# A change to a kernel

A Trainium2 kernel in raw Bass. Each change is traced through the code before it is run; then its result is given, and at the end why.

## The inputs

From the reference program:

~~~python
D_MODEL = 1024
BATCH = 1
SEQ = 256
DEPTH = 2
GRID_W = 64
CTX_LEN = 256
HEAD_DIM = 64
MIX_WIDTH = 1024
N_MOD = 9
FFN_HIDDEN = 2816
NORM_EPS = 1e-6
FOURIER_GROUPS = 4
FOURIER_WIDTH = FOURIER_GROUPS * HEAD_DIM
GLA_HEADS = 6
GLA_DK = 64
GLA_DV = 128
GLA_GATE_RANK = 16
GLA_TAU = 16.0
GLA_CHUNK = 64
CONV_GROUPS = 4
CONV_WIDTH = CONV_GROUPS * HEAD_DIM
CONV_TAPS = 3
DIFF_HEADS = 6
DIFF_DV = 2 * HEAD_DIM
Q_BLOCK = 128
ROPE_THETA = 10000.0
ROPE_AXIS_DIM = HEAD_DIM // 2
N_EVEN = (DEPTH + 1) // 2
N_ODD = DEPTH // 2
EVEN_SPLITS = (FOURIER_WIDTH, GLA_HEADS * GLA_DK, GLA_HEADS * GLA_DK, GLA_HEADS * GLA_DV, GLA_HEADS * GLA_DV, GLA_GATE_RANK, GLA_GATE_RANK)
EVEN_IN = sum(EVEN_SPLITS)
ODD_SPLITS = (CONV_WIDTH, CONV_WIDTH, CONV_WIDTH, DIFF_HEADS * 2 * HEAD_DIM, DIFF_HEADS * 2 * HEAD_DIM, DIFF_HEADS * DIFF_DV)
ODD_IN = sum(ODD_SPLITS)
N_MIXERS = 2
RET_QK_DIM = 256
RET_HEADS = D_MODEL // RET_QK_DIM
RET_V_DIM = 2 * RET_QK_DIM
RET_CHUNK = 128
def setup_inputs(seed=0):
    out = dict(first_inputs(seed))
    for name, value in second_inputs(seed + 1).items():
        if name != "x":
            out[name + "_2"] = value
    return out
def setup_inputs(seed=0):
    import zlib
    import numpy as np
    out = dict(_drawn_inputs(seed))
    spreads = {}
    factors = {'ada_b': 2.928,
     'norm_ffn1': 4.454,
     'norm_ffn2': 4.954,
     'gla_gate_b': 6.765,
     'gla_norm': 5.666,
     'conv_b': 187.438,
     'lambda_q1': 8.0,
     'lambda_k1': 8.0,
     'lambda_q2': 3.47,
     'diff_norm': 25.463,
     'rel_bias_2': 5.267}
    for name, (base, spread) in spreads.items():
        noise = np.random.default_rng([zlib.crc32(name.encode()), seed]).standard_normal(out[name].shape)
        drawn = base * np.exp(spread * noise) if base else spread * noise
        out[name] = jnp.asarray(drawn.astype(out[name].dtype))
    for name, factor in factors.items():
        out[name] = (out[name] * factor).astype(out[name].dtype)
    return out
~~~

## The kernel

This version passes the check below. Parts that the changes do not touch are left out, as marked.

~~~python
import math
from contextlib import ExitStack
import numpy as np
import concourse.bass as bass
from concourse import mybir
P = 128
F32 = mybir.dt.float32
F32R = mybir.dt.float32r
ALU = mybir.AluOpType
ACT = mybir.ActivationFunctionType
AX = mybir.AxisListType.X
D = 1024
KC = D // P
T = 256
# ... lines 15 to 18 left out
EPS_RMS = 1e-6
# ... lines 20 to 26 left out
ATT_HEADS, ATT_GROUPS = 16, 3
# ... lines 28 to 47 left out
        self.name, self.sem, self.step, self.value, self.at = name, sem, step, 0, {}
# ... lines 49 to 51 left out
    def then_inc(self, signal, *events):
        signal.value += signal.step
        for event in events:
            assert self.ins is None or signal.at[event] == signal.value, (signal.name, event)
            assert self.ins is not None or event not in signal.at, (signal.name, event)
            signal.at[event] = signal.value
        if self.ins is not None:
            self.ins.then_inc(signal.sem, signal.step)
# ... lines 60 to 65 left out
    def wait_ge(self, signal, event):
        if self.eng is None:
            return
        n = signal.at[event]
        if n > self.waited.get(signal.name, 0):
            self.eng.wait_ge(signal.sem, n)
            self.waited[signal.name] = n
# ... lines 73 to 76 left out
    def activation(self, out, in_, func, scale=1.0, bias=0.0, accum=None):
        if accum is None:
            return Issued(self.eng and self.eng.activation(out, in_, func, bias=bias, scale=scale))
        return Issued(self.eng and self.eng.activation(out, in_, func, bias=bias, scale=scale, accum_out=accum))
    def tensor_tensor(self, out, a, b, op):
        return Issued(self.eng and self.eng.tensor_tensor(out, a, b, op))
    def tensor_scalar(self, out, a, s1, op0, s2=None, op1=None):
        if s2 is None:
            return Issued(self.eng and self.eng.tensor_scalar(out, a, s1, None, op0))
        return Issued(self.eng and self.eng.tensor_scalar(out, a, s1, s2, op0, op1))
    def scalar_tensor_tensor(self, out, a, s, b, op0, op1):
        return Issued(self.eng and self.eng.scalar_tensor_tensor(out, a, s, b, op0, op1))
# ... lines 89 to 100 left out
    def bank(self, name, signal, event, hold=False, of=None):
        if of is not None:
            b = of[self.turns.get(of, 0) % len(of)]
            self.turns[of] = self.turns.get(of, 0) + 1
        else:
            while self.turn in self.holds:
                self.turn = (self.turn + 1) % 8
            b = self.turn
            self.turn = (b + 1) % 8
        if hold:
            self.holds.add(b)
        if b in self.used:
            self.wait_ge(*self.used[b])
        self.used[b] = (signal, event)
        self.k.bank_at[name] = b
        return self.k.psum[b]
# ... lines 117 to 120 left out
        self.tag, self.hi, self.lo = tag, hi, lo
class Unit:
    pass
class Kernel:
    def small(self, name, a=0, b=None):
        s, e = SMALL_AT[name]
        return self.small_t[:, s + a:(e if b is None else s + b)]
    def mod(self, layer, part):
        at = (layer * MODS + part) * KC
        return self.mod_t[:, at:at + KC, :]
    def place(self, name, at, shape, dtype=F32):
# ... lines 132 to 135 left out
    def out_of(self, name):
        return self.psum[self.bank_at[name]]
# ... lines 138 to 141 left out
def take(e, name, w, k0, kn, c0, cn, split=True, book=False, summed=False):
# ... lines 143 to 146 left out
        u.name, u.index, u.kn, u.cn, u.split, u.summed = name, len(k.stream), kn, cn, split, summed
# ... lines 148 to 179 left out
def act_split(e, name, ahead=2):
    k = e.k
    end = min(k.units[name].turn + ahead + 1, len(k.split))
    while e.splits < end:
        u = k.split[e.splits]
        e.wait_ge(k.raw_in[u.slot], u.index)
        if u.turn >= NSPLIT:
            e.wait_ge(k.product, k.split[u.turn - NSPLIT].last)
        e.activation(u.hi_flat, u.raw_flat, ACT.Copy).then_inc(k.w_hi, u.index)
        e.splits += 1
def dve_split(e, name, ahead=2):
    k = e.k
    end = min(k.units[name].turn + ahead + 1, len(k.split))
    while e.splits < end:
        u = k.split[e.splits]
        e.wait_ge(k.w_hi, u.index)
        e.tensor_tensor(u.lo_flat, u.raw_flat, u.hi_flat.bitcast(F32), ALU.subtract).then_inc(k.w_lo, u.index)
        e.splits += 1
# ... lines 198 to 204 left out
def project(e, u, c, x, n, bank, ks=range(KC), k0=0, start=True, stop=True):
    for kk in ks:
# ... lines 207 to 221 left out
    for kk in order[1:]:
        if kk in aside:
# ... lines 224 to 233 left out
    for kk in range(KC):
# ... lines 235 to 240 left out
        bank = e.bank(names[q], *taken[q])
# ... lines 242 to 252 left out
    at = FOLDED.index(part)
# ... lines 254 to 262 left out
    layer, at = divmod(part, MODS)
    u = take(e, ("ada", part, c), k.io["ada_w"][layer], 0, KC, at * D + c * 256, 256, split=False)
    e.wait_ge(k.scalar, "cs")
    bank = e.bank(("ada", part), k.scalar, ("ada", part), hold=True) if c == 0 else k.out_of(("ada", part))
    for kk in range(KC):
# ... lines 268 to 285 left out
    bank = e.bank(("fold", part), k.vector, ("mod", part))
# ... lines 287 to 300 left out
def act_rows(e, part):
    k = e.k
    e.wait_ge(k.product, rows_free(part))
    e.activation(k.ada_rows[:, rows_buffer(part), :], k.out_of(("ada", part))[:, 0:256], ACT.Copy).then_inc(
# ... lines 305 to 320 left out
def dve_mod(e, part):
    k = e.k
    at = part * KC
    e.wait_ge(k.product, ("fold", part))
    e.wait_ge(k.load("small"), "small")
    bias = k.small("ada_b", at, at + KC).rearrange("p (c j o) -> p j c o", j=2, o=1).broadcast_to([P, 2, 4, 2])
    e.tensor_tensor(k.mod_t[:, at:at + KC, :].rearrange("p (c j) r -> p j c r", j=2),
                    k.out_of(("fold", part))[:, 0:16].rearrange("p (j c r) -> p j c r", j=2, c=4), bias,
                    ALU.add).then_inc(k.vector, ("mod", part))
# ... lines 330 to 342 left out
    layer, at = divmod(part, MODS)
# ... lines 344 to 352 left out
        bank = e.bank(("ada", part), k.scalar, ("ada", part), hold=True) if h == 0 else k.out_of(("ada", part))
# ... lines 354 to 383 left out
        for kk in range(4):
# ... lines 385 to 418 left out
def act_square(e, nid, kk, n, done):
# ... lines 420 to 422 left out
    if kk == 0:
        if nid:
            e.wait_ge(k.product, ("stat", nid - 1))
        e.activation(k.acc[:, 0:n], k.hT[:, 0, 0:n], ACT.Square).then_inc(k.scalar, ("square", nid, 0))
# ... lines 427 to 429 left out
    e.activation(k.sq[:, kk % 2, 0:n], k.hT[:, kk, 0:n], ACT.Square).then_inc(k.scalar, ("square", nid, kk))
def pool_square_sum(e, nid, n):
    k = e.k
    for kk in range(1, KC - 1):
# ... lines 434 to 436 left out
        e.tensor_tensor(k.acc[:, 0:n], k.acc[:, 0:n], k.sq[:, kk % 2, 0:n], ALU.add).then_inc(k.pooled, ("sum", nid, kk))
# ... lines 438 to 443 left out
def act_std(e, name, ncol, width, eps, stat, done):
    k = e.k
    e.wait_ge(k.product, done)
    e.activation(k.rs[:, 0:ncol], stat[:, 0:ncol], ACT.Sqrt, scale=1.0 / width,
                 bias=k.eps[:, 0:1] if eps == EPS_RMS else k.eps[:, 1:2]).then_inc(k.scalar, ("std", name))
# ... lines 449 to 461 left out
    bank = e.bank("spare", None, None)
# ... lines 463 to 465 left out
def pe_rms_rows(e, nid, n, taken):
# ... lines 467 to 483 left out
    rows = e.bank(("rows", nid), *taken, hold=True)
# ... lines 485 to 487 left out
        take(e, name, w, 0, KC, c0, 256, book=True)
# ... lines 489 to 496 left out
def act_prenorm(e, nid, n, layer, part, first):
# ... lines 498 to 501 left out
    for kk in range(KC):
        for c in range(n // T):
            cs = slice(c * T, (c + 1) * T)
            e.wait_ge(k.vector, ("scaled", nid, kk, c))
# ... lines 506 to 513 left out
def dve_prenorm(e, nid, n, layer, part, gain, first):
# ... lines 515 to 521 left out
    e.scalar_tensor_tensor(k.coef[:, :, :], k.mod(layer, part + 1), 1.0, g, ALU.add, ALU.mult).then_inc(
# ... lines 523 to 525 left out
    rows = k.out_of(("rows", nid))
    def scaled(kk):
# ... lines 528 to 536 left out
    for kk in range(KC):
        if 0 < kk < KC - 1:
            scaled(kk + 1)
        for c in range(n // T):
            cs = slice(c * T, (c + 1) * T)
            e.wait_ge(k.scalar, ("part", nid, kk, c))
            ins = e.scalar_tensor_tensor(k.x.lo[:, kk, cs], k.tmp[:, kk % 2, cs], k.mod(layer, part)[:, kk, c:c + 1],
                                         k.x.hi[:, kk, cs].bitcast(F32), ALU.add, ALU.subtract)
        ins.then_inc(k.vector, (("x", nid), "lo", kk))
        if kk == 0:
            scaled(1)
        if kk == 1:
            dve_split(e, first, ahead=1)
def dve_gate(e, stage, layer, part, factor):
# ... lines 551 to 554 left out
    e.tensor_scalar(k.gate[:, :, :], k.mod(layer, part), factor, ALU.mult).then_inc(k.vector, ("gate", stage))
def dve_gated(e, stage, half, kk, name, done, n):
    k = e.k
    bank = k.out_of(name)
    e.wait_ge(k.product, done)
    e.wait_ge(k.vector, ("gate", stage))
    for c in range(n // T):
        cs = slice(c * T, (c + 1) * T)
        ins = e.scalar_tensor_tensor(k.hT[:, kk, cs], bank[:, cs], k.gate[:, kk, c:c + 1], k.hT[:, kk, cs],
                                     ALU.mult, ALU.add)
    ins.then_inc(k.vector, ("h", stage, half, kk))
NORMED_BY = {"c0": 0, "att_out": 1, "c1": 2}
def dve_residual(e, stage, half, kk, name, done, first):
    k = e.k
    bank = k.out_of(name)
# ... lines 570 to 576 stand in the diff
        ins = e.tensor_tensor(k.hT[:, kk, 0:T], k.hT[:, kk, 0:T], bank[:, 0:T], ALU.add)
    ins.then_inc(k.vector, ("h", stage, half, kk))
def pool_sum(e, stage, which):
    k = e.k
    for kk in range(KC - 1):
        e.wait_ge(k.vector, ("h", stage, 1, kk))
        if kk:
            e.wait_ge(k.pooled, ("total", which, kk - 1))
            e.tensor_tensor(k.acc[:, 0:T], k.acc[:, 0:T], k.hT[:, kk, 0:T], ALU.add).then_inc(
                k.pooled, ("total", which, kk))
            e.wait_ge(k.scalar, ("square", "ln", which, kk))
            if kk > 1:
                e.wait_ge(k.pooled, ("spread", which, kk - 1))
            e.tensor_tensor(k.spread, k.spread, k.sq[:, kk % 2, 0:T], ALU.add).then_inc(k.pooled, ("spread", which, kk))
        else:
            e.tensor_copy(k.acc[:, 0:T], k.hT[:, 0, 0:T]).then_inc(k.pooled, ("total", which, 0))
# ... lines 593 to 627 left out
def act_ffn(e, f, n, between, gate, after):
# ... lines 629 to 634 left out
    def hid_hi(half, j0, j, q):
# ... lines 636 to 639 left out
        e.activation(hid.hi[:, j - j0 + q, 0:n], k.tmp[:, q, 0:n], ACT.Copy).then_inc(k.scalar, (hid.tag, "hi", j - j0 + q))
    for half, (j0, jn) in enumerate(HALVES):
        for j in range(j0, j0 + jn, 2):
            act_split(e, (f, "in", j, 0))
# ... lines 644 to 647 left out
            else:
                silu(j, 0)
                silu(j, 1)
                act_split(e, (f, "in", j, 1))
# ... lines 652 to 656 left out
        for c in range(KC // 2):
            act_split(e, (f, "out", half, c, 0))
            act_split(e, (f, "out", half, c, 1))
            after(e, half, 2 * c)
            after(e, half, 2 * c + 1)
            between(e)
def dve_ffn(e, f, n, ahead, between, gate, update):
    k, e.ada_owed = e.k, True
    def gated(half, j0, j, q):
        hid = hidden(k, (f, half))
# ... lines 667 to 673 stand in the diff
        e.tensor_tensor(k.tmp[:, q, 0:n], k.out_of(in_name(f, j, 1, q))[:, 0:n], k.sg[:, q, 0:n], ALU.mult).then_inc(
            k.vector, (f, "gated", j, q))
        e.wait_ge(k.scalar, (hid.tag, "hi", j - j0 + q))
        e.tensor_tensor(hid.lo[:, j - j0 + q, 0:n], k.tmp[:, q, 0:n], hid.hi[:, j - j0 + q, 0:n].bitcast(F32),
                        ALU.subtract).then_inc(k.vector, (hid.tag, "lo", j - j0 + q))
    for half, (j0, jn) in enumerate(HALVES):
        for j in range(j0, j0 + jn, 2):
            dve_split(e, (f, "in", j, 0))
            if j:
                dve_split(e, (f, "in", j, 1))
            ahead(e)
# ... lines 685 to 689 left out
        for c in range(KC // 2):
            dve_split(e, (f, "out", half, c, 0))
            dve_split(e, (f, "out", half, c, 1))
            ahead(e)
# ... lines 694 to 705 left out
def over_tiles(e, s, cols, split, out, between):
# ... lines 707 to 719 left out
def act_mix_out(e, s, between, after):
    e.ada_owed = True
    over_tiles(e, s, MIX_COLS, act_split, lambda i, name: after(e, 1, i), between)
def dve_mix_out(e, s, between, update):
    e.ada_owed = True
    over_tiles(e, s, MIX_COLS, dve_split, lambda i, name: update(e, 1, i, name, name), between)
# ... lines 726 to 736 left out
def act_deep_out(e, s, after):
    for c in range(KC // 2):
        act_split(e, (s, c, 0))
        act_split(e, (s, c, KC))
        after(e, 1, 2 * c)
        after(e, 1, 2 * c + 1)
def dve_deep_out(e, s, update):
    for c in range(KC // 2):
        dve_split(e, (s, c, 0))
        dve_split(e, (s, c, KC))
# ... lines 747 to 757 stand in the diff
    e.wait_ge(k.pooled, "mean")
    for tb in range(TB):
        e.matmul(means[:, tb:tb + 1], k.acc[:, tokens[tb]], k.mean[:, 0:1], tb == 0, False, loose=True)
    e.wait_ge(k.pooled, ("spread", which, KC - 2))
    for tb in range(TB):
        e.matmul(stat[:, tb:tb + 1], k.spread[:, tokens[tb]], k.mean[:, 0:1], tb == 0, False, loose=True)
    e.wait_ge(k.vector, ("h", LN_STAGES[which], 1, KC - 1))
    for tb in range(TB):
        mm = e.matmul(means[:, tb:tb + 1], k.hT[:, KC - 1, tokens[tb]], k.mean[:, 0:1], False, True, loose=True)
    mm.then_inc(k.product, ("mean_column", which))
    e.wait_ge(k.scalar, ("square", "ln", which, KC - 1))
    for tb in range(TB):
        mm = e.matmul(stat[:, tb:tb + 1], k.sq[:, (KC - 1) % 2, tokens[tb]], k.mean[:, 0:1], False, True, loose=True)
    mm.then_inc(k.product, ("square_column", which))
    e.matmul(bank[:, 0:T], k.mean, k.acc[:, 0:T], True, False)
    e.matmul(bank[:, 0:T], k.mean, k.hT[:, KC - 1, 0:T], False, True).then_inc(k.product, ("mean", which))
    pe_rows(e, TB, [rows[:, tb * P:(tb + 1) * P] for tb in range(TB)])
# ... lines 775 to 777 left out
def act_ln_square(e, which, kk):
# ... lines 779 to 786 left out
    out = k.sq[:, kk % 2, 0:T] if kk else k.spread
    e.activation(out, k.hT[:, kk, 0:T], ACT.Square).then_inc(k.scalar, ("square", "ln", which, kk))
def act_layer_norm(e, which, split=True):
    k = e.k
    e.wait_ge(k.product, ("mean_column", which))
    e.activation(k.rs[:, 0:TB], k.out_of(("ln_means", which))[:, 0:TB], ACT.Square).then_inc(k.scalar, ("mean_squared", which))
    e.wait_ge(k.vector, ("clamped", which))
# ... lines 794 to 808 stand in the diff
    e.wait_ge(k.product, ("square_column", which))
    e.wait_ge(k.scalar, ("mean_squared", which))
    e.tensor_tensor(k.rs[:, 2:2 + TB], stat[:, 0:TB], k.rs[:, 0:TB], ALU.subtract).then_inc(k.vector, ("varied", which))
    e.wait_ge(k.vector, ("varied", which))
    e.tensor_scalar(k.rs[:, 4:4 + TB], k.rs[:, 2:2 + TB], 0.0, ALU.max).then_inc(k.vector, ("clamped", which))
    dve_diags(e, ("ln", which), TB, k.rs[:, 6:6 + TB])
    rows = k.out_of(("ln_rows", which))
# ... lines 816 to 852 stand in the diff
    return ap.rearrange("p (a b) -> p a b", b=1)
class Even:
    def __init__(self, k):
        n = 2 * T
        self.gw = k.place("gla_gw", MID, [P, 2, 384])
        self.qd = k.place("gla_qd", MID + 4096, [P, 3, 2, n])
        self.zf = k.place("gla_zf", MID + 16384, [P, 4, 256])
# ... lines 860 to 869 left out
        self.att = [two[:, 0, :, :], two[:, 1, :, :], self.kd[:, 1, :, :]]
# ... lines 871 to 883 left out
        at = 64 * (par ^ hl)
# ... lines 885 to 910 left out
    bank = e.bank("even_g", k.scalar, "zg")
# ... lines 912 to 940 left out
        bank = e.bank(("gates", m, d), k.vector, ("biased", m, d))
        e.matmul(bank[:, :], t.gw[96:128, d, m * P:(m + 1) * P], t.zg[96:128, :], True, True).then_inc(
            k.product, ("gates", m, d))
def pe_fourier(e, t, c):
    k = e.k
    bank = e.bank(("four_d", c), k.scalar, ("four_y", c))
    for s in range(2):
        along = e.bank(("four_t", 2 * c + s), k.scalar, ("four_a", 2 * c + s))
        e.wait_ge(k.load("four_t"), "four_t")
        e.wait_ge(k.vector, ("rows", 0, 3))
# ... lines 951 to 959 left out
def pe_pair_inside(e, t, m):
    k = e.k
    for d in range(2):
        bank = e.bank(("keys", m, d), k.scalar, ("ksn", m, d))
# ... lines 964 to 978 left out
    e.wait_ge(k.vector, ("rows", 1536, 3))
# ... lines 980 to 1013 left out
def pe_pair_turn(e, t, m):
    k = e.k
    for hd in (2 * m, 2 * m + 1):
        bank = e.bank(("gla_turn", hd), k.vector, ("gla_y", hd), of=EVEN_HEADS)
        e.wait_ge(k.vector, ("normed", "gla", hd))
# ... lines 1019 to 1029 left out
def act_even(e):
    k, n = e.k, 2 * T
    t = Even(k)
    def qk(i, name):
        e.wait_ge(k.product, name)
        dst = t.qd[:, i, 1, :] if i < 3 else t.kd[:, i - 3, 1, :]
        e.activation(dst, k.out_of(name)[:, :], ACT.Copy, scale=GLA_DK ** -0.5 if i < 3 else 1.0).then_inc(k.scalar, ("qk", i))
# ... lines 1037 to 1039 left out
    e.activation(t.zg[96:128, :], k.out_of("even_g")[96:128, :], ACT.Copy).then_inc(k.scalar, "zg")
# ... lines 1041 to 1070 left out
def act_gates(e, t, m):
# ... lines 1072 to 1076 left out
    for d in range(2):
        l = t.ks[:, m, d, :]
        e.wait_ge(k.scalar, ("gate_exp", m, d))
        e.activation(l, l, ACT.Ln, bias=k.one[:, 0:1]).then_inc(k.scalar, ("gate_ln", m, d))
# ... lines 1081 to 1095 left out
def act_keys(e, t, m):
    k = e.k
    for d in range(2):
        e.wait_ge(k.product, ("keys", m, d))
        e.activation(t.ks[:, m, d, :], k.out_of(("keys", m, d))[:, :], ACT.Copy).then_inc(k.scalar, ("ksn", m, d))
def act_fourier(e, t, c):
    k = e.k
    for s in range(2):
# ... lines 1104 to 1107 left out
        e.activation(t.fa[:, s, :], k.out_of(("four_t", i))[:, :], ACT.Copy).then_inc(k.scalar, ("four_a", i))
    e.wait_ge(k.product, ("four_d", 2 * c + 1))
    e.activation(t.out.hi[:, c, :], k.out_of(("four_d", c))[:, :], ACT.Copy).then_inc(k.scalar, (("mix", 0), "hi", c))
    e.activation(t.fy[:, c, :], k.out_of(("four_d", c))[:, :], ACT.Copy).then_inc(k.scalar, ("four_y", c))
def act_spreads(e, t, m):
    k = e.k
    for hd in (2 * m, 2 * m + 1):
# ... lines 1115 to 1121 left out
        e.activation(k.rs[:, 4 * hd:4 * hd + 4], k.rs[:, 4 * hd:4 * hd + 4], ACT.Sqrt, scale=1.0 / GLA_DV,
                     bias=k.eps[:, 0:1]).then_inc(k.scalar, ("gla_std", hd))
def act_high(e, t, m):
    k = e.k
    for hd in (2 * m, 2 * m + 1):
        e.wait_ge(k.vector, ("gla_y", hd))
        e.activation(t.out.hi[:, 2 + hd, :], t.r[:, hd, :], ACT.Copy).then_inc(k.scalar, (("mix", 0), "hi", 2 + hd))
def dve_even(e):
# ... lines 1130 to 1133 left out
    for i, c0 in enumerate(EVEN_ROWS):
        dve_split(e, ("even", c0))
        at = c0 - 1024
        for tb in range(4):
            e.wait_ge(k.product, ("even", c0, tb))
            dst = t.v[:, tb, at:at + 256] if c0 else t.zf[:, tb, :]
            e.tensor_copy(dst, k.out_of(("even", c0, tb))[:, 0:256]).then_inc(k.vector, ("rows", c0, tb))
# ... lines 1141 to 1156 left out
    for c in range(2):
        e.wait_ge(k.scalar, ("four_y", c))
        e.wait_ge(k.product, ("four_t", 3))
        e.tensor_tensor(t.out.lo[:, c, :], t.fy[:, c, :], t.out.hi[:, c, :].bitcast(F32), ALU.subtract).then_inc(
# ... lines 1161 to 1168 left out
def dve_gates(e, t, m):
    k = e.k
    for d in range(2):
# ... lines 1172 to 1175 left out
        e.tensor_scalar(t.temp(m, d), k.out_of(("gates", m, d))[:, :], k.small("gate_b", d * 3 + m, d * 3 + m + 1),
                        ALU.add).then_inc(k.vector, ("biased", m, d))
# ... lines 1178 to 1181 left out
def dve_log_gates(e, t, m):
    k = e.k
    for d in range(2):
        e.wait_ge(k.scalar, ("gate_ln", m, d))
        e.scalar_tensor_tensor(t.temp(m, d), t.temp(m, d), 0.0, t.ks[:, m, d, :], ALU.min, ALU.subtract).then_inc(
            k.vector, ("log_gate", m, d))
def dve_decays(e, t, m):
    k = e.k
    e.wait_ge(k.load("seg"), "seg")
    for d in range(2):
# ... lines 1192 to 1195 left out
        e.tensor_tensor(by_chunk(t.ks[:, m, d, :]), gla_ends(t, m, d).broadcast_to([P, NCH, GLA_CHUNK]),
                        by_chunk(t.temp(m, d)), ALU.subtract).then_inc(k.vector, ("to_end", m, d))
# ... lines 1198 to 1245 left out
def dve_gated_heads(e, t, m):
    k = e.k
    for hd in (2 * m, 2 * m + 1):
# ... lines 1249 to 1251 left out
        if hd % 2 == 0:
            e.scalar_tensor_tensor(r, y, k.small("gla_norm"), r, ALU.mult, ALU.mult).then_inc(k.vector, ("gla_y", hd))
# ... lines 1254 to 1256 left out
        e.scalar_tensor_tensor(r[:, :, 1, :], y[:, :, 0, :], k.small("gla_norm"), r[:, :, 1, :], ALU.mult, ALU.mult).then_inc(
            k.vector, ("gla_y", hd))
    for hd in (2 * m, 2 * m + 1):
        e.wait_ge(k.scalar, (("mix", 0), "hi", 2 + hd))
        e.tensor_tensor(t.out.lo[:, 2 + hd, :], t.r[:, hd, :], t.out.hi[:, 2 + hd, :].bitcast(F32), ALU.subtract).then_inc(
# ... lines 1262 to 1287 left out
    bank = e.bank(("rope", tag, i), k.vector, ("rope_sin", tag, i))
# ... lines 1289 to 1291 left out
def dve_rope(e, t, tag, i, dst, cos, sin):
# ... lines 1293 to 1300 left out
    e.tensor_tensor(dst, dst, t.rt[:, s, :], ALU.add).then_inc(k.vector, ("turned", tag, i))
# ... lines 1302 to 1320 left out
        self.sq = k.place("df_sq", MID + 48192, [P, P])
# ... lines 1322 to 1358 left out
        bank = e.bank((s, col, j), k.scalar, ("raw", "odd", i))
# ... lines 1360 to 1368 left out
        bank = e.bank(("odd_v", c, tb), k.vector, ("odd_v", c, tb), of=ODD_V)
# ... lines 1370 to 1414 left out
    bank = e.bank(("diff_turn", i), k.scalar, ("aT", i), of=ODD_TURN)
# ... lines 1416 to 1422 left out
    g, at = divmod(i, 4)
    bank = e.bank(("diff_o", g), k.vector, ("diff_normed", 4 * g + 3), of=ODD_SUM) if at == 0 else k.out_of(("diff_o", g))
# ... lines 1425 to 1431 left out
    bank = e.bank(("diff_f", g), k.vector, (("mix", 1), "lo", 3 + 2 * g), of=ODD_SCORES)
# ... lines 1433 to 1436 left out
def act_odd(e):
# ... lines 1438 to 1450 left out
        bank = k.out_of((*name, j))
# ... lines 1452 to 1459 left out
    def exp(i):
        for s in range(2):
# ... lines 1462 to 1464 left out
            e.activation(t.e[:, i % t.NS, s, :], k.out_of(("diff", i, s))[:, :], ACT.Exp, scale=HD ** -0.5,
                         bias=t.sc[:, i, 2 + s:3 + s], accum=t.sc[:, i, 4 + s:5 + s]).then_inc(k.scalar, ("diff_exp", i, s))
    def turned(i):
# ... lines 1468 to 1470 left out
        e.activation(t.aT[:, i % t.NS, :, :], k.out_of(("diff_turn", i))[:, :].rearrange("p (a b) -> p a b", a=4),
                     ACT.Copy).then_inc(k.scalar, ("aT", i))
# ... lines 1473 to 1479 left out
    def root(g):
        e.wait_ge(k.vector, ("diff_spread", g))
        e.activation(t.norm[:, 1, 4 * g:4 * g + 4], t.norm[:, 0, 4 * g:4 * g + 4], ACT.Sqrt, scale=1.0 / (2 * HD),
                     bias=k.eps[:, 0:1]).then_inc(k.scalar, ("diff_std", g))
    def high(g):
        e.wait_ge(k.product, ("diff_f", g))
        e.wait_ge(k.vector, "diff_gain")
        e.activation(t.out.hi[:, 2 + 2 * g:4 + 2 * g, :], k.out_of(("diff_f", g))[:, :].rearrange("p (a b) -> p a b", a=2),
                     ACT.Copy, scale=k.lam[:, 6:7]).then_inc(k.scalar, *[(("mix", 1), "hi", 2 + 2 * g + h) for h in range(2)])
# ... lines 1489 to 1517 left out
    for c in range(2):
        e.wait_ge(k.vector, ("conv", c, 4))
        e.activation(t.out.hi[:, c, :], t.y[:, c, :], ACT.Copy).then_inc(k.scalar, (("mix", 1), "hi", c))
def dve_odd(e):
# ... lines 1522 to 1549 left out
    def normed(g):
# ... lines 1551 to 1559 left out
    def low(g):
        e.wait_ge(k.scalar, (("mix", 1), "hi", 3 + 2 * g))
        e.scalar_tensor_tensor(t.out.lo[:, 2 + 2 * g:4 + 2 * g, :],
                               k.out_of(("diff_f", g))[:, :].rearrange("p (a b) -> p a b", a=2), k.lam[:, 6:7],
                               t.out.hi[:, 2 + 2 * g:4 + 2 * g, :].bitcast(F32), ALU.mult, ALU.subtract).then_inc(
                                   k.vector, *[(("mix", 1), "lo", 2 + 2 * g + h) for h in range(2)])
    e.tensor_scalar(k.lam[:, 6:7], k.small("diff_norm"), 1.0 - LAM_INIT, ALU.mult).then_inc(k.vector, "diff_gain")
# ... lines 1567 to 1601 left out
    for c in range(2):
        e.wait_ge(k.scalar, (("mix", 1), "hi", c))
        e.tensor_tensor(t.out.lo[:, c, :], t.y[:, c, :], t.out.hi[:, c, :].bitcast(F32), ALU.subtract).then_inc(
            k.vector, (("mix", 1), "lo", c))
def dve_lambda(e):
# ... lines 1607 to 1609 left out
    e.tensor_tensor(lv[:, 4:5], lv[:, 3:4], lv[:, 2:3], ALU.subtract).then_inc(k.vector, "lambda_difference")
    e.wait_ge(k.vector, "lambda_difference")
    e.tensor_scalar(lv[:, 5:6], lv[:, 4:5], -LAM_INIT, ALU.add).then_inc(k.vector, "lambda")
def dve_convolution(e, t):
    k = e.k
    for j in range(2):
# ... lines 1616 to 1620 left out
        e.tensor_scalar(y, u, tap[1], ALU.mult, k.small("conv_b", j, j + 1), ALU.add).then_inc(k.vector, ("conv", j, 1))
        e.wait_ge(k.vector, ("conv", j, 1))
        e.scalar_tensor_tensor(t.y[:, j, 1:T], u[:, 0:T - 1], tap[0], t.y[:, j, 1:T], ALU.mult, ALU.add).then_inc(
            k.vector, ("conv", j, 2))
        e.wait_ge(k.vector, ("conv", j, 2))
        e.scalar_tensor_tensor(t.y[:, j, 0:T - 1], u[:, 1:T], tap[2], t.y[:, j, 0:T - 1], ALU.mult, ALU.add).then_inc(
# ... lines 1627 to 1629 left out
def dve_diff_combine(e, t, i):
# ... lines 1631 to 1639 left out
    e.scalar_tensor_tensor(a, second, c[:, 7:8], a, ALU.mult, ALU.add).then_inc(k.vector, ("diff_a", i))
# ... lines 1641 to 1656 left out
        self.S = k.place("rt_S", XN + 16384, [P, RET_HEADS, 384])
        self.y = k.place("rt_y", XN + 22528, [P, 2, TB, RET_DV])
        self.sq = k.place("rt_sq", XN + 30720, [P, RET_DV])
# ... lines 1660 to 1713 left out
    bank = e.bank(("ret_s", hd), k.vector, ("ret_S", hd))
    e.wait_ge(k.vector, ("turned", "ret", 15))
    for jb, (i0, i1, at) in enumerate(((0, T, 0), (P, T, T))):
# ... lines 1717 to 1725 left out
    bank = e.bank(("ret_o", hd, 0), k.scalar, ("ret_y", hd, 0))
    e.matmul(bank[:, :], t.S[:, hd, 0:P], t.v[:, 0, vs], True, True).then_inc(k.product, ("ret_o", hd, 0))
    bank = e.bank(("ret_o", hd, 1), k.scalar, ("ret_y", hd, 1))
# ... lines 1729 to 1733 left out
        bank = e.bank(("ret_t", hd, i), k.vector, ("ret_gated", hd, i))
# ... lines 1735 to 1740 left out
def act_retention(e):
    k = e.k
    t = Retention(k)
    def raw(i):
# ... lines 1745 to 1748 left out
        e.activation(t.raw[:, i % 4, :], k.out_of(name)[:, 0:T], ACT.Copy).then_inc(k.scalar, ("raw", "ret", i))
    def outputs(hd):
        for tb in range(TB):
# ... lines 1752 to 1754 left out
            e.activation(t.y[:, hd % 2, tb, :], k.out_of(("ret_o", hd, tb))[:, :], ACT.Copy, accum=t.sums(hd, tb)).then_inc(
                k.scalar, ("ret_y", hd, tb))
    def spreads(hd):
# ... lines 1758 to 1764 left out
        e.activation(t.rstd(hd), t.spread(hd), ACT.Sqrt, scale=1.0 / RET_DV, bias=k.eps[:, 1:2]).then_inc(
            k.scalar, ("ret_std", hd))
    def high(hd):
        for i in range(2):
            m = 4 * hd + 2 * i
            e.wait_ge(k.vector, ("ret_gated", hd, i))
            e.activation(t.out.hi[:, m:m + 2, :], t.gate[:, m:m + 2, :], ACT.Copy).then_inc(
# ... lines 1772 to 1792 left out
def dve_retention(e):
# ... lines 1794 to 1802 left out
    def outputs(hd):
# ... lines 1804 to 1808 left out
        for tb in range(TB):
            y = t.y[:, hd % 2, tb, :]
            e.tensor_scalar(y, y, t.neg_mean(hd, tb), ALU.add, t.rstd(hd, tb), ALU.mult).then_inc(
                k.vector, ("ret_normed", hd, tb))
    def gated(hd):
# ... lines 1814 to 1820 left out
        for i in range(2):
            m = 4 * hd + 2 * i
            e.wait_ge(k.scalar, ("ret", "hi", m + 1))
            e.tensor_tensor(t.out.lo[:, m:m + 2, :], t.gate[:, m:m + 2, :], t.out.hi[:, m:m + 2, :].bitcast(F32),
                            ALU.subtract).then_inc(k.vector, ("ret", "lo", m), ("ret", "lo", m + 1))
# ... lines 1826 to 1858 left out
class Dilated:
# ... lines 1860 to 1874 left out
        self.bias = [[k.hT[:, 3 * h:3 * h + 3, T:2 * T] for h in range(2)], [bias1[:, h, :, :] for h in range(2)]]
# ... lines 1876 to 1879 left out
        at = (2 if r == 0 else 0) + h
        return self.sc[:, p, at:at + 1]
    def den(self, p, r, h=None):
        at = 6 if r == 0 else 4
        return self.sc[:, p, at:at + 2] if h is None else self.sc[:, p, at + h:at + h + 1]
    def inv(self, p, r, h=None):
        at = 10 if r == 0 else 8
        return self.sc[:, p, at:at + 2] if h is None else self.sc[:, p, at + h:at + h + 1]
    def rows(self, p, r, h):
# ... lines 1889 to 1891 left out
def att_cols(part):
    return [3072 * part + 256 * c for c in range(12)]
def att_v_units(s):
    at = 3 * (s // 2) + 2 * (s % 2)
# ... lines 1896 to 1903 left out
    k = e.k
    t = Dilated(k)
    for g in range(3):
        e.wait_ge(k.vector, ("bias_rows", g))
        e.dma_start(k.io["bias_rows"][g], t.wide[:, g, :]).then_inc(k.load("bias_rows"), ("bias_rows", g))
def sp_bias_windows(p):
    def issue(e):
# ... lines 1911 to 1917 stand in the diff
            e.dma_start(t.bias[p][h], k.io["bias_windows"](2 * p + h)).then_inc(k.bias_in[2 * (p % 2) + h], p)
    return issue
def pe_dilated(e, x):
    k, w = e.k, e.k.io["attn_w_in"]
    t = Dilated(k)
    k.after(2, sp_bias_tables)
    for part in range(2):
        pe_tiles(e, ("att", part), w, att_cols(part), x, T, lambda i: (k.scalar, ("att", part, i)), lambda e: None)
        if part == 0:
            rel = k.small("rel_bias")
# ... lines 1928 to 1935 left out
    for p, ahead in ((2, 7), (3, 9), (4, 10), (5, 12), (6, 13), (7, 15)):
        k.after(ahead, sp_bias_windows(p))
# ... lines 1938 to 1940 left out
        bank = e.bank(("att_v", j, g), k.vector, ("att_v", j, g), of=ATT_SUM)
# ... lines 1942 to 1972 left out
def pe_att_scores1(e, t, p):
    k = e.k
    banks = [[e.bank(("att_s", p, h, i), k.vector, ("att_sum", p, h, i), of=ATT_SCORES) for h in range(2)] for i in range(2)]
    e.wait_ge(k.scalar, ("att", 1, 23))
# ... lines 1977 to 1994 left out
    bank = e.bank(("att_t", p, r), k.scalar, ("pT", p, r), of=ATT_TURN)
# ... lines 1996 to 2004 left out
        bank = e.bank(("att_t", p, 3 + h), k.scalar, ("pT", p, 3 + h), of=ATT_TURN)
# ... lines 2006 to 2011 left out
    bank = e.bank(("att_o", p), k.scalar, ("att_taken", p), of=ATT_SUM)
# ... lines 2013 to 2023 left out
def act_dilated(e):
    k = e.k
    t = Dilated(k)
    def out(part):
        def copy(i, name):
# ... lines 2029 to 2031 left out
            e.activation((t.k if part else t.q)[:, i, :], k.out_of(name)[:, 0:T], ACT.Copy).then_inc(
                k.scalar, ("att", part, i))
        return copy
    def exp(p, r):
        for h in range(2):
            E = t.rows(p, r, h)
            e.wait_ge(k.vector, ("att_max", p, r, h))
            e.activation(E, E, ACT.Exp, bias=t.neg_max(p, r, h), accum=t.den(p, r, h)).then_inc(k.scalar, ("att_exp", p, r, h))
    def turned(p, r):
        bank = k.out_of(("att_t", p, r))
# ... lines 2042 to 2044 left out
        if r < 3:
            e.activation(t.pT[:, 2 * r:2 * r + 2, 1:3, :], bank[:, :].rearrange("p (a b c) -> p a b c", a=2, b=2),
                         ACT.Copy).then_inc(k.scalar, ("pT", p, r))
        else:
            at = 3 * (r - 3)
            e.activation(t.pT[:, at:at + 3, 0, :], bank[:, 0:3 * P].rearrange("p (a b) -> p a b", a=3), ACT.Copy).then_inc(
                k.scalar, ("pT", p, r))
    for part in range(2):
        over_tiles(e, ("att", part), att_cols(part), act_split, out(part), lambda e: None)
    for s in range(t.PAIRS + 2):
# ... lines 2055 to 2059 left out
        if s == t.PAIRS:
            act_split(e, ("att_out", 0))
        if s >= 2:
            e.wait_ge(k.product, ("att_o", s - 2))
            if s >= 4:
                e.wait_ge(k.vector, ("att", "lo", s - 4))
            e.activation(t.taken[:, s % 2, :], k.out_of(("att_o", s - 2))[:, 0:T], ACT.Copy).then_inc(
# ... lines 2067 to 2070 left out
        if s >= 2:
# ... lines 2072 to 2074 left out
            e.activation(t.out.hi[:, s - 2, :], t.taken[:, s % 2, :], ACT.Copy).then_inc(k.scalar, ("att", "hi", s - 2))
        if s < t.PAIRS:
            exp(s, 0)
        if len(units) > 1:
            act_split(e, ("att_v", *units[1]))
# ... lines 2080 to 2082 left out
def dve_dilated(e):
    k = e.k
    t = Dilated(k)
    over_tiles(e, ("att", 0), att_cols(0), dve_split, lambda i, name: None, lambda e: None)
    e.wait_ge(k.load("mask"), "mask")
    for g in range(3):
        e.wait_ge(k.product, ("bias_rows", g))
        e.tensor_tensor(t.wide[:, g, :], k.out_of(("bias_rows", g))[0:16, 0:384], t.mk[:, g, :], ALU.add).then_inc(
            k.vector, ("bias_rows", g))
    over_tiles(e, ("att", 1), att_cols(1), dve_split, lambda i, name: None, lambda e: None)
# ... lines 2093 to 2099 stand in the diff
            k.vector, ("att_v", j, g))
    def inverse(p, r):
        e.wait_ge(k.scalar, ("att_exp", p, r, 1))
        e.reciprocal(t.inv(p, r), t.den(p, r)).then_inc(k.vector, ("att_inv", p, r))
    for s in range(t.PAIRS + 2):
        units = att_v_units(s)
        if units:
            dve_split(e, ("att_v", *units[0]))
        if s == t.PAIRS:
            dve_split(e, ("att_out", 0))
# ... lines 2110 to 2118 left out
        if s >= 2:
            e.wait_ge(k.scalar, ("att", "hi", s - 2))
            e.tensor_tensor(t.out.lo[:, s - 2, :], t.taken[:, s % 2, :], t.out.hi[:, s - 2, :].bitcast(F32),
                            ALU.subtract).then_inc(k.vector, ("att", "lo", s - 2))
        if len(units) > 1:
            dve_split(e, ("att_v", *units[1]))
            values(units[1])
def dve_att_sums1(e, t, p):
    k = e.k
    for i in range(2):
        for h in range(2):
            E, turned = t.rows(p, 1, h), t.bias[p][h][:, :, ::-1]
# ... lines 2131 to 2136 left out
            e.scalar_tensor_tensor(E[:, gs, :], k.out_of(("att_s", p, h, i))[:, 0:n * T].rearrange("p (g c) -> p g c", g=n),
                                   HD ** -0.5, turned[:, gs, :], ALU.mult, ALU.add).then_inc(k.vector, ("att_sum", p, h, i))
    for h in range(2):
        e.wait_ge(k.vector, ("att_sum", p, h, 1))
        e.minus_max(t.neg_max(p, 1, h), t.rows(p, 1, h).rearrange("p g c -> p (g c)")).then_inc(k.vector, ("att_max", p, 1, h))
def dve_att_sums0(e, t, p):
    k = e.k
    for h in range(2):
# ... lines 2145 to 2147 left out
        e.scalar_tensor_tensor(t.rows(p, 0, h), k.out_of(("att_s", p, h, 2))[:, 0:3 * P].rearrange("p (g c) -> p g c", g=3),
                               HD ** -0.5, t.bias[p][h][:, :, ::-1][:, :, P:T], ALU.mult, ALU.add).then_inc(
                                   k.vector, ("att_sum", p, h, 2))
    for h in range(2):
        e.wait_ge(k.vector, ("att_sum", p, h, 2))
        e.minus_max(t.neg_max(p, 0, h), t.rows(p, 0, h).rearrange("p g c -> p (g c)")).then_inc(k.vector, ("att_max", p, 0, h))
# ... lines 2154 to 2166 left out
def pe_start(e, x):
# ... lines 2168 to 2179 left out
    rows = e.bank(("rows", 0), k.vector, ("scaled", 0, KC - 1), hold=True)
# ... lines 2181 to 2186 left out
        bank, i = parts[c], c if at else 4 + c
        u = start_unit(e, i)
        for kk in range(KC):
# ... lines 2190 to 2196 left out
        bank = e.bank(("start_fold", c), k.vector, ("first_mod", c))
# ... lines 2198 to 2230 left out
def act_start(e):
    k, n = e.k, 2 * T
    for kk in range(KC):
        e.wait_ge(k.load(f"hT{kk // 2}"), "hT")
# ... lines 2235 to 2237 left out
        e.activation(out, k.hT[:, kk, 0:n], ACT.Square).then_inc(k.scalar, ("square", 0, kk))
    act_split(e, START[0], ahead=0)
    act_std(e, 0, n // P, D, EPS_RMS, k.out_of(("stat", 0)), ("stat", 0))
    act_split(e, START[1], ahead=0)
    for c in range(4):
# ... lines 2243 to 2245 left out
        e.activation(k.ada_rows[:, c % 2, :], k.out_of(("start", c))[:, 0:256], ACT.Copy).then_inc(k.scalar, ("start", c))
        e.wait_ge(k.vector, ("first_mod", c))
        for kk in range(2 * c, 2 * c + 2):
            e.wait_ge(k.vector, ("scaled", 0, kk))
# ... lines 2250 to 2253 left out
def dve_start(e):
    k, n = e.k, 2 * T
    for kk in range(1, KC):
# ... lines 2257 to 2259 left out
        e.tensor_tensor(k.acc[:, 0:n], k.acc[:, 0:n], k.sq[:, kk % 2, 0:n], ALU.add).then_inc(k.vector, ("first_sum", kk))
    dve_diags(e, 0, n // P)
    dve_split(e, START[0], ahead=0)
    dve_split(e, START[1], ahead=0)
    rows = k.out_of(("rows", 0))
# ... lines 2265 to 2271 left out
    for c in range(4):
# ... lines 2273 to 2275 left out
        for part in (1, 0):
            bias = k.small("ada_b", part * KC + 2 * c, part * KC + 2 * c + 2).rearrange("p (k o) -> p k o", o=1)
            e.tensor_tensor(k.mod(0, part)[:, chunks, :], sums[:, :, 1 - part, :], bias.broadcast_to([P, 2, 2]), ALU.add).then_inc(
                k.vector, *([("first_scale", c)] if part else [("first_mod", c)]))
        gain = k.small("norm_ffn1", 2 * c, 2 * c + 2).rearrange("p (k o) -> p k o", o=1).broadcast_to([P, 2, 2])
        e.wait_ge(k.vector, ("first_scale", c))
        e.scalar_tensor_tensor(k.coef[:, chunks, :], k.mod(0, 1)[:, chunks, :], 1.0, gain, ALU.add, ALU.mult).then_inc(
# ... lines 2283 to 2286 left out
        for kk in range(2 * c, 2 * c + 2):
# ... lines 2288 to 2294 left out
            ins.then_inc(k.vector, ("scaled", 0, kk))
            low(kk)
def pe_program(e):
    k, io = e.k, e.k.io
    e.wait_ge(k.load("ident"), "ident")
    e.wait_ge(k.load("small"), "small")
# ... lines 2301 to 2329 left out
def act_program(e):
    k = e.k
    e.wait_ge(k.load("small"), "small")
    e.wait_ge(k.pooled, "cs_zeros")
    e.activation(k.cs[:, :, 6:8], k.small("cond").rearrange("p (k c) -> p k c", c=2), ACT.Silu).then_inc(k.scalar, "cs")
# ... lines 2335 to 2352 left out
    for kk in range(KC):
        e.wait_ge(k.vector, ("final_norm", kk))
        e.activation(k.x2.hi[:, kk, :], k.hT[:, kk, 0:T], ACT.Copy).then_inc(k.scalar, (("x", 6), "hi", kk))
# ... lines 2356 to 2369 left out
def dve_program(e):
    k = e.k
    e.wait_ge(k.load("small"), "small")
# ... lines 2373 to 2393 left out
    for kk in range(KC):
        e.scalar_tensor_tensor(k.hT[:, kk, 0:T], k.hT[:, kk, 0:T], k.small("final_norm", kk, kk + 1),
                               k.out_of(("rows", 6))[:, 0:T], ALU.mult, ALU.mult).then_inc(k.vector, ("final_norm", kk))
        e.wait_ge(k.scalar, (("x", 6), "hi", kk))
        e.tensor_tensor(k.x2.lo[:, kk, :], k.hT[:, kk, 0:T], k.x2.hi[:, kk, :].bitcast(F32), ALU.subtract).then_inc(
# ... lines 2399 to 2410 left out
def pool_program(e):
# ... lines 2412 to 2430 left out
    e.memset(k.mean, 1.0 / D).then_inc(k.pooled, "mean")
    pool_sum(e, "ret_out", 0)
    for which, stage in ((0, "c0"), (1, "att_out"), (2, "c1")):
# ... lines 2434 to 2437 left out
def sp_program(e):
    k, io = e.k, e.k.io
    e.dma_start(k.small_t[:, :], io["small"]).then_inc(k.load("small"), "small")
    for i in range(4):
        e.dma_start(k.hT[:, 2 * i:2 * i + 2, :], io["hT"][:, 2 * i:2 * i + 2, :]).then_inc(k.load(f"hT{i}"), "hT")
# ... lines 2443 to 2445 left out
        for at, others in k.others:
# ... lines 2447 to 2450 left out
    for kk in range(0, KC, 2):
        e.wait_ge(k.scalar, ("normed", 3, kk + 1))
        e.dma_start(io["out"][:, kk:kk + 2, :], k.hT[:, kk:kk + 2, 0:T]).then_inc(k.load("out"), ("out", kk))
    e.wait_ge(k.load("out"), ("out", KC - 2))
def build(nc, io):
    with ExitStack() as ctx:
# ... lines 2457 to 2462 left out
        k.hT, k.small_t, k.ident = sb("hT", [P, KC, 2 * T]), sb("small", [P, SMALL_N]), sb("ident", [P, P])
# ... lines 2464 to 2466 left out
        k.mean = k.cs[:, :, :].rearrange("p k c -> p (k c)")[:, 0:P]
        k.coef, k.gate, k.rs, k.rs2 = sb("coef", [P, KC, 2]), sb("gate", [P, KC, 2]), sb("rs", [P, 24]), sb("rs2", [P, 24])
        k.diag, k.lam = sb("diag", [P, 4, P]), sb("lam", [P, 8])
        k.raw = sb("w_raw", [P, NRAW, UNIT])
        k.whi, k.wlo = sb("w_hi", [P, NSPLIT, UNIT], F32R), sb("w_lo", [P, NSPLIT, UNIT], F32R)
        k.work = (nc.sbuf_base + 31) // 32 * 32
        assert k.work + WORK <= nc.sbuf_top
        k.placed = {}
        k.psum = [ctx.enter_context(nc.psum_tensor(f"bank{i}", [P, 512], F32)) for i in range(8)]
# ... lines 2476 to 2481 stand in the diff
        k.sums = [k.place(f"sums{i}", MID + 49152 + 4096 * i, [P, 2, 512]) for i in range(2)]
        k.x2 = Operand(None, k.place("x2_hi", XN, [P, KC, T], F32R), k.place("x2_lo", XN + 8192, [P, KC, T], F32R))
        k.x = Operand(None, k.place("x_hi", XN, [P, KC, 2 * T], F32R), k.place("x_lo", XN + 16384, [P, KC, 2 * T], F32R))
        k.product = Signal("product", sem("s_product"))
        k.scalar, k.w_hi = Signal("scalar", sem("s_scalar")), Signal("w_hi", sem("s_w_hi"))
        k.vector, k.w_lo = Signal("vector", sem("s_vector")), Signal("w_lo", sem("s_w_lo"))
        k.pooled = Signal("pooled", sem("s_pooled"))
        k.raw_in = [Signal(f"raw{i}", sem(f"s_raw{i}"), 16) for i in range(NRAW)]
        k.bias_in = [Signal(f"bias{i}", sem(f"s_bias{i}"), 16) for i in range(4)]
        k.loads, k.bank_at = {}, {}
        k.stream, k.split, k.units, k.others = [], [], {}, []
        counting = [True]
        def after(ahead, others):
            if counting[0]:
                k.others.append((len(k.stream) + ahead, others))
        k.after = after
# ... lines 2498 to 2588 left out
def kernel(**inp):
# ... lines 2590 to 2592 left out
    small = {
# ... lines 2594 to 2602 left out
    both = np.concatenate([a["x"][0], a["ctx"][0]], 0)
# ... lines 2604 to 2616 left out
    rows = nc.dram_tensor("bias_rows", [ATT_GROUPS, ATT_HEADS, 384], F32, kind="Internal")
# ... lines 2618 to 2623 left out
~~~

## The check

Each version is built for the chip and then run in the instruction-level simulator with its race detector on. The run must end, and the outputs must be finite and agree with the reference within bounds. A version can fail by a data race, a semaphore race, a deadlock, NaN or inf, wrong values, a read of memory that it has not written, or a refusal by the build. The simulator fills memory that was never written with NaN and refuses most reads of bytes that still belong to an earlier tile.

## Change 1, to the kernel above

~~~diff
--- before.py
+++ after.py
@@ -570,7 +570,7 @@
     e.wait_ge(k.product, done)
     if half == first:
         if stage in NORMED_BY:
-            e.wait_ge(k.pooled, ("normed", NORMED_BY[stage], kk))
+            e.wait_ge(k.scalar, ("normed", NORMED_BY[stage], kk))
         ins = e.scalar_tensor_tensor(k.hT[:, kk, 0:T], k.hT[:, kk, 0:T], ALPHA, bank[:, 0:T], ALU.mult, ALU.add)
     else:
         e.wait_ge(k.vector, ("h", stage, half - 1, kk))
@@ -667,7 +667,7 @@
         e.wait_ge(k.product, in_name(f, j, 1, q))
         e.wait_ge(k.scalar, (f, "silu", j, q))
         if j == 0 and f in NORMED_BY:
-            e.wait_ge(k.pooled, ("normed", NORMED_BY[f], KC - 1))
+            e.wait_ge(k.scalar, ("normed", NORMED_BY[f], KC - 1))
         if j > j0:
             e.wait_ge(k.scalar, (hid.tag, "hi", j - 2 - j0 + q))
             e.wait_ge(k.vector, (hid.tag, "lo", j - 2 - j0 + q))
@@ -747,11 +747,16 @@
         for q in range(2):
             update(e, 1, 2 * c + q, (s, 256 * c, q), ((s, 256 * c, q), KC))
 LN_STAGES = ("ret_out", "c0", "att_out", "c1")
+def ln_tmp(k, kk):
+    at = kk // 2 % 2 * T
+    return k.tmp[:, kk % 2, at:at + T]
+def ln_first(which):
+    return (("att", 0), att_cols(0)[0]) if which == 1 else (f"c{which // 2}", "in", 0, 0)
 def pe_layer_norm(e, which):
     k = e.k
     means = e.bank(("ln_means", which), k.scalar, ("mean_squared", which))
     stat = e.bank(("ln_stat", which), k.vector, ("varied", which))
-    bank = e.bank(("mean", which), k.vector, ("centred", which, KC - 1))
+    bank = e.bank(("mean", which), k.vector, ("centred", which, 1 if which < 3 else KC - 1))
     rows = e.bank(("ln_rows", which), k.vector, ("scaled", "ln", which, KC - 1), hold=True)
     tokens = [slice(tb * P, (tb + 1) * P) for tb in range(TB)]
     e.wait_ge(k.pooled, ("total", which, KC - 2))
@@ -794,15 +799,19 @@
     e.activation(k.rs[:, 6:6 + TB], k.rs[:, 4:4 + TB], ACT.Sqrt, bias=k.eps[:, 1:2]).then_inc(k.scalar, ("std", ("ln", which)))
     if which in (0, 2):
         e.activation(k.rs[:, 8:9], k.eps[:, 1:2], ACT.Silu).then_inc(k.scalar, ("silu_table", which))
+    if split:
+        e.wait_ge(k.product, ("mean", which))
+        e.wait_ge(k.vector, ("centred", which, 0))
+        e.activation(k.mean_row, k.out_of(("mean", which))[:, 0:T], ACT.Copy).then_inc(k.scalar, ("mean_row", which))
     for kk in range(KC):
         bias = k.small("ln_bias", which * KC + kk, which * KC + kk + 1)
         e.wait_ge(k.vector, ("scaled", "ln", which, kk))
         if split:
-            e.activation(k.x2.hi[:, kk, 0:T], k.tmp[:, kk % 2, 0:T], ACT.Identity, bias=bias).then_inc(
+            e.activation(k.x2.hi[:, kk, 0:T], ln_tmp(k, kk), ACT.Identity, bias=bias).then_inc(
                 k.scalar, (("ln", which), "hi", kk))
-        else:
-            e.activation(k.hT[:, kk, 0:T], k.tmp[:, kk % 2, 0:T], ACT.Identity, bias=bias).then_inc(
-                k.scalar, ("normed", which, kk))
+            if kk == 3:
+                act_split(e, ln_first(which), ahead=2)
+        e.activation(k.hT[:, kk, 0:T], ln_tmp(k, kk), ACT.Identity, bias=bias).then_inc(k.scalar, ("normed", which, kk))
 def dve_layer_norm(e, which, split=True):
     k = e.k
     stat = k.out_of(("ln_stat", which))
@@ -816,37 +825,42 @@
     e.wait_ge(k.product, ("mean", which))
     mean = k.out_of(("mean", which))[:, 0:T]
     def centred(kk):
-        e.tensor_tensor(k.hT[:, kk, 0:T], k.hT[:, kk, 0:T], mean, ALU.subtract).then_inc(k.vector, ("centred", which, kk))
+        if split and kk:
+            e.wait_ge(k.scalar, ("mean_row", which))
+        e.tensor_tensor(k.hT[:, kk, 0:T], k.hT[:, kk, 0:T], k.mean_row if split and kk else mean, ALU.subtract).then_inc(
+            k.vector, ("centred", which, kk))
     def scaled(kk):
         gain = k.small("ln_gain", which * KC + kk, which * KC + kk + 1)
-        if kk >= 2:
-            e.wait_ge(k.pooled if split else k.scalar, ("normed", which, kk - 2))
+        if kk >= 4:
+            e.wait_ge(k.scalar, ("normed", which, kk - 4))
             if split:
-                e.wait_ge(k.vector, (("ln", which), "lo", kk - 2))
-        e.wait_ge(k.vector, ("centred", which, kk))
-        e.scalar_tensor_tensor(k.tmp[:, kk % 2, 0:T], k.hT[:, kk, 0:T], gain, rows[:, 0:T], ALU.mult, ALU.mult).then_inc(
+                e.wait_ge(k.vector, (("ln", which), "lo", kk - 4))
+        e.wait_ge(k.pooled if split and kk > 1 else k.vector, ("centred", which, kk))
+        e.scalar_tensor_tensor(ln_tmp(k, kk), k.hT[:, kk, 0:T], gain, rows[:, 0:T], ALU.mult, ALU.mult).then_inc(
             k.vector, ("scaled", "ln", which, kk))
     def low(kk):
         bias = k.small("ln_bias", which * KC + kk, which * KC + kk + 1)
         e.wait_ge(k.scalar, (("ln", which), "hi", kk))
-        e.scalar_tensor_tensor(k.x2.lo[:, kk, 0:T], k.tmp[:, kk % 2, 0:T], bias, k.x2.hi[:, kk, 0:T].bitcast(F32),
+        e.scalar_tensor_tensor(k.x2.lo[:, kk, 0:T], ln_tmp(k, kk), bias, k.x2.hi[:, kk, 0:T].bitcast(F32),
                                ALU.add, ALU.subtract).then_inc(k.vector, (("ln", which), "lo", kk))
     centred(0)
     e.wait_ge(k.product, ("row", e.diags - 1))
     scaled(0)
     for kk in range(1, KC):
-        centred(kk)
+        if kk == 1 or not split:
+            centred(kk)
         scaled(kk)
         if split:
             low(kk - 1)
+            if kk == 4:
+                dve_split(e, ln_first(which), ahead=2)
     if split:
         low(KC - 1)
 def pool_layer_norm(e, which):
     k = e.k
-    for kk in range(KC):
-        e.wait_ge(k.vector, ("scaled", "ln", which, kk))
-        e.tensor_scalar(k.hT[:, kk, 0:T], k.tmp[:, kk % 2, 0:T], k.small("ln_bias", which * KC + kk, which * KC + kk + 1),
-                        ALU.add).then_inc(k.pooled, ("normed", which, kk))
+    e.wait_ge(k.scalar, ("mean_row", which))
+    for kk in range(2, KC):
+        e.tensor_tensor(k.hT[:, kk, 0:T], k.hT[:, kk, 0:T], k.mean_row, ALU.subtract).then_inc(k.pooled, ("centred", which, kk))
 def by_chunk(ap):
     return ap.rearrange("p (c i) -> p c i", i=GLA_CHUNK)
 def columns(ap):
@@ -1911,7 +1925,7 @@
         k = e.k
         t = Dilated(k)
         e.wait_ge(k.load("bias_rows"), ("bias_rows", 2))
-        e.wait_ge(k.pooled, ("normed", 1, KC - 1))
+        e.wait_ge(k.scalar, ("normed", 1, KC - 1))
         for h in range(2):
             if p >= 2:
                 e.wait_ge(k.vector, ("att_sum", p - 2, 1, 2))
@@ -2093,7 +2107,7 @@
     def values(u):
         j, g = u
         e.wait_ge(k.product, ("att_v", j, g))
-        e.wait_ge(k.pooled, ("normed", 1, KC - 1))
+        e.wait_ge(k.scalar, ("normed", 1, KC - 1))
         if j >= 2:
             e.wait_ge(k.product, ("att_o", 2 * j - 3))
         e.tensor_copy(t.v[:, j % 2, :, g, :], k.out_of(("att_v", j, g))[:, :].rearrange("p (b c) -> p b c", b=TB)).then_inc(
@@ -2476,6 +2490,7 @@
         k.acc = k.place("acc", TEMPS, [P, 2 * T])
         k.spread = k.acc[:, T:2 * T]
         k.sq = k.place("sq", TEMPS + 2048, [P, 2, 2 * T])
+        k.mean_row = k.sq[:, 0, T:2 * T]
         k.tmp = k.place("tmp", TEMPS + 6144, [P, 2, 2 * T])
         k.sg = k.sq2 = k.place("sg", TEMPS + 10240, [P, 2, 2 * T])
         k.ada_rows = k.place("ada_rows", TEMPS + 14336, [P, 2, 256])
~~~

### Trace

1. Hunks in order.
 - `dve_residual`, `dve_ffn`, `sp_bias_windows`, `values`: the `("normed", which, kk)` wait moves from `k.pooled` to `k.scalar`.
 - `ln_tmp`: four slots of [P,256] in `k.tmp`. `ln_first`: a unit name per layer norm.
 - `pe_layer_norm`: the "mean" bank is released at `centred` 1 for which<3.
 - `act_layer_norm`: new copy of the mean into `k.mean_row`, new `act_split` at kk==3, and the hT write for every `which`.
 - `dve_layer_norm`: `centred` only for 0 and 1 when split, waits four trips back, `dve_split` at kk==4.
 - `pool_layer_norm`: subtracts the mean for kk 2..7 instead of adding the bias.
 - `build`: `k.mean_row = k.sq[:, 0, T:2 * T]`.

2. Moved `normed` waits. ACT now runs `e.activation(k.hT[:, kk, 0:T], ln_tmp(k, kk), ACT.Identity, bias=bias).then_inc(k.scalar, ("normed", which, kk))` outside the `if split`, so the event exists on `scalar` for which 0..3, once each. Pool no longer issues it. `NORMED_BY` names which 0, 1, 2, and the printed readers all changed. The output DMA already used `k.scalar` for which 3. A left-out reader of the old pooled event would fail at `signal.at[event]`; none is printed.

3. Slots of `ln_tmp`: kk=0 gives row 0 at 0; 1 row 1 at 0; 2 row 0 at 256; 3 row 1 at 256; kk=4 returns to row 0 at 0. Reuse distance is 4. `scaled(4)` waits on scalar `normed` 0 and vector `lo` 0. The readers of slot 0 are ACT hi 0, ACT normed 0 (later in ACT's FIFO) and DVE low 0, so both waits cover them. `low(0)` is issued at kk=1, before `scaled(4)`. At kk=7 the waits are normed 3 and lo 3; `low(3)` was issued at kk=4. For which 3 there is no low, and normed kk-4 suffices.

4. Does the mean copy form a cycle? DVE: clamped, `dve_diags` (needs ACT std), wait product mean, `centred(0)`, row wait, `scaled(0)`, then `centred(1)` waits on `mean_row`. ACT: std, Silu for 0 and 2, wait mean and `centred` 0, copy, then trip 0 waits on `scaled` 0. PE's mean matmul needs acc, hT and squares, nothing later from DVE or ACT. Every wait points backwards; the order is acyclic.

5. Mean bank conflicts. DVE reads it in `centred(0)`; ACT reads only after `("centred", which, 0)`. `centred(1)` reads `k.mean_row`, since `split and kk` holds. The Trainium skill's PSUM page counts even read against read on one bank and quadrant as a collision, so this ordering matters, and the wait provides it. Release at `centred` 1: that instruction follows DVE's wait on `mean_row`, which follows the ACT read, so the next PE write is behind both readers. For which 3 DVE reads the bank through kk=7 and the release is still KC-1.

6. `k.mean_row` bytes: `sq` row 0, columns 256..511. The squares use `out = k.sq[:, kk % 2, 0:T] if kk else k.spread`, columns 0..255 only, and PE's last square read is row 1, columns 0..255. So the bytes are disjoint within a layer norm. The earlier 2T squares that cover columns 256..511 belong to the stages that carry both sets of tokens, before any layer norm. The next layer norm's overwrite comes behind `scaled` 7 of this one, which waited on Pool's last read.

7. Pool's hT traffic. For kk=2..7 Pool subtracts `k.mean_row` in place, after `e.wait_ge(k.scalar, ("mean_row", which))`. Other accessors of hT[:,kk]: residual writes precede product mean (PE waits for `h` KC-1, and DVE is FIFO); ACT's squares come before `mean_row` on its own queue, and `square` 7 reaches PE before the mean product; PE's last read of hT[:,7] is inside that product. Then `scaled(kk)` waits on pooled for `kk > 1`, and the ACT write waits on `scaled`. For kk=0 and 1 the vector events exist. Both Pool operands lie in SBUF, legal for GpSimd, and each element stays in its own partition, so no Q7 core reads another's output.

8. Pool's removed `scaled` waits: do its next writes now run early? The next `pool_sum` waits for `("h", stage, 1, 0)` before touching acc, far past PE's use of the old acc. No loss there.

9. Early weight splits. `ln_first(0)` is `("c0","in",0,0)`, matching `(f, "in", j, 0)`; which 2 gives "c1". For which 1 it is `(("att",0), 0)`; the maker of tile names is left out, yet `act_split(e, ("att_out", 0))` shows the (stage, column) form. With ahead=2 ACT splits up to turn t+2, and waits on the product of unit t+2-NSPLIT. Could that be a unit that itself needs this norm? NSPLIT is left out. In `act_dilated`, however, `if s == t.PAIRS: act_split(e, ("att_out", 0))` runs with the default ahead=2 before hi of the last pair is issued (at s = PAIRS+1). With NSPLIT 2 that would wait for a product needing a later ACT instruction, so the passing code implies at least 3. Then the wait names at most t-1, a product ahead of this layer norm on PE.

10. DVE's `dve_split` at kk==4 needs w_hi from ACT at kk==3. ACT reaches it after hi 3, needing only `scaled` 3, already issued. ACT's normed 3 comes after the split; DVE needs it first at `scaled(7)`, after its own split. Later calls with the same name find `e.splits` already at `end`.

11. Raw loads: for which 1, `k.after(2, sp_bias_tables)` sits in the SP stream around the third attention unit, which the early split now needs. Its body is left out, so whether it waits on something later than this norm cannot be seen. The printed `bias_rows` wait body follows DVE work after all twelve part-0 units; placed at ahead 2, it would already hang the passing kernel, so it is presumably another issue function.

12. Later users of the wider tmp: the feed-forward write of `k.tmp[:, q, 0:n]` waits at j==0 for scalar normed 7, and DVE's low reads are covered by its wait for product `in_name(f, j, 1, q)`, since that product needs every `x2.lo`. The attention windows wait for normed 1, 7, which lies behind every read of tmp and mean_row. The placement of the mask table is left out.

13. Arithmetic: hT = ((h-mean)·gain·row)+bias, as before, and hi plus low still use the same sum. `mean_row` is an fp32 copy of the PSUM mean.

14. No printed line yields a fault. The riskiest new access is Pool's in-place write of hT against DVE's read, closed by `e.wait_ge(k.pooled if split and kk > 1 else k.vector, ("centred", which, kk))`. What remains is the unseen SP work around the third attention unit, which could only show as a hang. The forecast is a pass.

Verdict before the run: it passes the check (chance of passing: 83 in 100).

### Result

The version passed the check. It also gave the right result on a Trainium2 chip.

## Why change 1 passed

A near version failed with a data race:

~~~text
PsumBankConflict: PSUM bank conflict (core 0): DVE READ(bank0) and the earlier Activation READ(bank0) both use PSUM bank 0, partitions 0-31, and nothing orders them: the earlier instruction is Activation instruction #827 and engine DVE is only synchronized with Activation instructions through #825.
Prior Instruction I-21094 : ACT Activation wait:S[s_product]>=853 out=[dt.float32@sq_50_set+256:[[1024, 128], [1, 256]]] in=[dt.float32@bank0_set:[[512, 128], [1, 256]], 0, 1, 0] func=ActivationFunctionType.Copy  update:S[s_scalar]++1
[cut]
~~~

From that version to this one:

~~~diff
--- before.py
+++ after.py
@@ -802,4 +802,5 @@
     if split:
         e.wait_ge(k.product, ("mean", which))
+        e.wait_ge(k.vector, ("centred", which, 0))
         e.activation(k.mean_row, k.out_of(("mean", which))[:, 0:T], ACT.Copy).then_inc(k.scalar, ("mean_row", which))
     for kk in range(KC):
~~~

The place most likely to break is the PSUM bank of ("mean", which). When `split` holds, DVE reads it in `centred(0)` and ACT reads it to fill `k.mean_row`. PE's ("mean", which) event releases both readers but does not order them against each other.

The line that does is `e.wait_ge(k.vector, ("centred", which, 0))`, placed before ACT's copy. `centred(1)` then waits for ("mean_row", which) and reads SBUF, so DVE never returns to the bank. The next PE user waits for `centred` 1, which lies behind both reads.

The near version lacks only that wait. Its message names an ACT Copy, I-21094, from `bank0_set` to `sq_50_set+256`, the place of `k.mean_row`, waiting only on `s_product`. DVE is synchronized with ACT through #825, not #827. The DVE instruction is not named; it is likely `centred(0)`, since `centred(1)` reads `k.mean_row`.

The rule comes from the message, and the Trainium skill's PSUM page agrees: two engines must not read one bank and quadrant at once, reads against reads included, and colliding readers mostly get wrong data. The near version on a chip: not run.

The trace in hindsight. The forecast was right. Step 5 decided it: it found both readers of the mean bank, cited the read-against-read rule and quoted the closing wait. Step 14 instead ranked Pool's write of `k.hT` as riskiest.

Step 12 is false in "behind every read of tmp": ("normed", 1, 7) does not follow DVE's `low(7)`, which waits only for hi 7. The window loader's other wait, on ("bias_rows", 2), follows later DVE work and covers that read.

Step 6 (earlier wide squares), step 9 (NSPLIT and the tile name) and step 11 (body of `sp_bias_tables`) rested on left-out lines. The pass settles the hang doubt of steps 9 and 11 for this build.

To carry over. When a change adds a second engine reading a PSUM bank, check that a wait orders the two readers in one direction, because a shared wait on the producing matmul does not.
